# A change to a kernel

A Trainium2 kernel in Tile for eight cores. Each change is traced through the code before it is run; then its result is given, and at the end why.

## The inputs

From the reference program:

~~~python
D_MODEL = 1024
BATCH = 1
SEQ = 1024
DEPTH = 1
D_MIX = D_MODEL
GDN_HEADS = 4
GDN_HEAD_DIM = 128
GDN_WIDTH = GDN_HEADS * GDN_HEAD_DIM
POOL_WINDOWS = (2, 4, 8, 16)
POOL_GROUPS = len(POOL_WINDOWS)
POOL_WIDTH = D_MIX - GDN_WIDTH
POOL_GROUP_DIM = POOL_WIDTH // POOL_GROUPS
CONV_K = 4
CHUNK = 64
D_FF = ((8 * D_MODEL // 3 + 255) // 256) * 256
D_IN = 4 * GDN_WIDTH + 2 * GDN_HEADS + POOL_WIDTH
N_MOD = 9
EPS = 1e-6
kernel_name = "hybrid_gdn_pool_macaron_adaln"
_drawn_inputs = setup_float32
def setup_float32(seed: int = 0) -> dict:
    key = jax.random.key(0)
    ks = jax.random.split(key, 24)
    f32 = jnp.float32
    L, D = DEPTH, D_MODEL
    def nrm(k, shape, scale):
        return jax.random.normal(k, shape, f32) * scale
    def gain(k, shape):
        return 1.0 + 0.02 * jax.random.normal(k, shape, f32)
    dt = jnp.exp(jax.random.uniform(ks[11], (L, GDN_HEADS), f32, np.log(1e-3), np.log(1e-1)))
    return {
        "x": nrm(ks[0], (BATCH, SEQ, D), 1.0),
        "c": nrm(ks[1], (BATCH, D), 1.0),
        "w_ada": nrm(ks[2], (L, D, N_MOD * D), 0.5 * D ** -0.5),
        "b_ada": nrm(ks[3], (L, N_MOD * D), 0.01),
        "norm_ffn1": gain(ks[4], (L, D)),
        "ffn1_gate": nrm(ks[5], (L, D, D_FF), D ** -0.5),
        "ffn1_up": nrm(ks[6], (L, D, D_FF), D ** -0.5),
        "ffn1_down": nrm(ks[7], (L, D_FF, D), D_FF ** -0.5),
        "norm_mix": gain(ks[8], (L, D)),
        "w_in": nrm(ks[9], (L, D, D_IN), D ** -0.5),
        "conv_w": nrm(ks[10], (L, CONV_K, 3 * GDN_WIDTH), CONV_K ** -0.5),
        "a_log": jnp.log(jax.random.uniform(ks[12], (L, GDN_HEADS), f32, 1.0, 16.0)),
        "dt_bias": dt + jnp.log(-jnp.expm1(-dt)),
        "gdn_norm": gain(ks[13], (L, GDN_HEAD_DIM)),
        "pool_w": nrm(ks[14], (L, POOL_GROUPS, POOL_GROUP_DIM, POOL_GROUP_DIM), POOL_GROUP_DIM ** -0.5),
        "pool_scale": gain(ks[15], (L, POOL_WIDTH)),
        "w_out": nrm(ks[16], (L, D_MIX, D), D_MIX ** -0.5),
        "norm_ffn2": gain(ks[17], (L, D)),
        "ffn2_gate": nrm(ks[18], (L, D, D_FF), D ** -0.5),
        "ffn2_up": nrm(ks[19], (L, D, D_FF), D ** -0.5),
        "ffn2_down": nrm(ks[20], (L, D_FF, D), D_FF ** -0.5),
        "final_norm": gain(ks[21], (D,)),
    }
def setup_float32(seed=0):
    import zlib
    import numpy as np
    out = dict(_drawn_inputs(seed))
    spreads = {}
    factors = {'b_ada': 5.518,
     'norm_ffn1': 8.0,
     'norm_mix': 8.0,
     'a_log': 2.745,
     'gdn_norm': 38.744,
     'pool_scale': 28.714,
     'norm_ffn2': 40.699,
     'final_norm': 7.84}
    for name, (base, spread) in spreads.items():
        noise = np.random.default_rng([zlib.crc32(name.encode()), seed]).standard_normal(out[name].shape)
        drawn = base * np.exp(spread * noise) if base else spread * noise
        out[name] = __import__('jax').numpy.asarray(drawn.astype(out[name].dtype))
    for name, factor in factors.items():
        out[name] = (out[name] * factor).astype(out[name].dtype)
    return out
def setup_inputs():
    return {k: jnp.asarray(v).astype(jnp.bfloat16) for k, v in setup_float32(0).items()}
~~~

## The kernel

This version passes the check below. Parts that the changes do not touch are left out, as marked.

~~~python
import math
import concourse.bass as bass
from concourse import mybir
from concourse.libnrt import PhysicalAddress, get_dma_mask_from_physical, logical_to_physical_core_id
BF = mybir.dt.bfloat16
F32 = mybir.dt.float32
I32 = mybir.dt.int32
AF = mybir.ActivationFunctionType
ALU = mybir.AluOpType
AX = mybir.AxisListType
GROUPS = [list(range(8))]
ALL = ("core_a", "core_b", "hbm")
# ... lines 13 to 18 stand in the diff
KSTEPS = [[(3 * r + c, r) for r in range(7)] + ([(21, 7)] if c == 2 else []) for c in range(3)]
def input_shard_spec():
    return {"w_ada": (None, ALL, None), "c": (None, ALL)}
def kernel(tc, ins, outs):
    nc = tc.nc
    pid = nc.partition_id()
    with (
        tc.sbuf_pool(name="const", bufs=1) as cp,
        tc.sbuf_pool(name="big", bufs=1) as bp,
        tc.sbuf_pool(name="arena_w", bufs=1) as aw,
        tc.sbuf_pool(name="arena_p", bufs=1) as ap,
        tc.sbuf_pool(name="work", bufs=2) as wp,
# ... lines 31 to 33 left out
    ):
        _body(tc, nc, pid, ins, outs, cp, bp, aw, ap, wp, op, pp, pq)
def _body(tc, nc, pid, ins, outs, cp, bp, aw, ap, wp, op, pp, pq):
    def bank(name, dtype=F32):
        return pp.tile([128, 512 if dtype == F32 else 1024], dtype, tag="bank", name=name)
    def bank2(name, dtype=F32):
        return pq.tile([128, 512 if dtype == F32 else 1024], dtype, tag="bank2", name=name)
    def H(t, h):
        return t[:, h * 128:(h + 1) * 128]
    def pv(t, n):
        return t.rearrange("p (h t) -> p h t", h=n)
    def W(name, shape, dtype, offset):
        return aw.tile(shape, dtype, name=name, offset=offset)
    def P(name, shape, dtype, offset):
        return ap.tile(shape, dtype, name=name, offset=offset)
    def exchange(out, in_, **kw):
        with tc.collective(replica_groups=GROUPS, shared_outs=[out], sems=1) as cc:
            (recv,) = cc.sems
            inc = cc.remote_dma_broadcast_einops(out, in_, remote_sem=recv, **kw)
            cc.wait_inc(recv, inc, acquire=[out])
    def dep(later, earlier, sync=True):
        tc.add_manual_dep(later.ins, earlier.ins.name, mybir.DependencyInfo(
            mybir.DependencyClass.Sync if sync else mybir.DependencyClass.NoSync, mybir.DependencyReason.DATA), reason="order")
    tab = {"load": None, "users": []}
    def table(name):
        ld = nc.scalar.preload_act_table_set(name)
        for ins_ in tab["users"]:
            dep(ld, ins_, False)
        tab["load"], tab["users"] = ld, []
    def act_t(*a, **kw):
        ins_ = nc.scalar.activation(*a, **kw)
        dep(ins_, tab["load"], False)
        tab["users"].append(ins_)
        return ins_
    loads = []
    def load(out, in_, lag=3):
        ins_ = nc.sync.dma_start(out=out, in_=in_)
        if lag and len(loads) >= lag:
            dep(ins_, loads[-lag])
        loads.append(ins_)
        return ins_
# ... lines 75 to 81 stand in the diff
    nc.sync.dma_start(out=wadaA[:, 0:2048], in_=ins["w_ada"][0, :, 0:2048])
    load(xt[:, 2], xv[:, 2])
    load(xt[:, 3], xv[:, 3], 0)
# ... lines 85 to 97 stand in the diff
    nc.sync.dma_start(out=rowb[8:16, :], in_=ins["norm_ffn2"][0].rearrange("(a p) -> a p", p=128))
    nc.sync.dma_start(out=rowb[16:20, :], in_=ins["pool_scale"][0].rearrange("(a p) -> a p", p=128))
# ... lines 100 to 106 stand in the diff
    load(u1[:, 4:8], uv1[:, 4:8, bass.ds(off, 384)])
    xo = P("xo", [128, 1024], BF, 40448)
    load(xo[:], ins["x"][0, bass.ds(pid * 128, 128), :])
    xh = P("xh", [HL, 1024], BF, 42496)
    nc.sync.dma_start(out=xh[:], in_=ins["x"][0, bass.ds(hoff, HL), :])
    alog = cp.tile([128, 4], BF, name="alog")
    nc.sync.dma_start(out=alog[:], in_=ins["a_log"][0].partition_broadcast(128))
    dtb = cp.tile([128, 4], BF, name="dtb")
    nc.sync.dma_start(out=dtb[:], in_=ins["dt_bias"][0].partition_broadcast(128))
    load(wadaA[:, 2048:3584], ins["w_ada"][0, :, 2048:3584])
    load(wadaA[:, 3584:5120], ins["w_ada"][0, :, 3584:5120])
    wd1 = bp.tile([128, 22, 1024], BF, name="wd1", tag="wd")
    wdv = ins["ffn1_down"][0].rearrange("(g p) d -> p g d", p=128)
    for g in range(0, 22, 2):
        load(wd1[:, g:g + 2], wdv[:, g:g + 2])
    pw = bp.tile([128, 4, 128], BF, name="pw")
    load(pw[:], ins["pool_w"][0].rearrange("g i o -> i g o"))
    fnb = bp.tile([128, 1024], BF, name="fnb")
# ... lines 125 to 131 left out
    ident = cp.tile([128, 128], BF, name="ident")
# ... lines 133 to 135 left out
    epst = cp.tile([128, 1], F32, name="epst")
# ... lines 137 to 151 left out
    vec = cp.tile([128, 101], F32, name="vec")
    def modpart(lo, hi, nm, wada, base):
        n = hi - lo
        ps = bank("ps_mod" + nm)
# ... lines 156 to 161 left out
        exchange(every[:], part[:], repeat="R p f -> S p R f")
        return every, cpy
    def modsum(lo, hi, every):
        i1 = nc.vector.tensor_reduce(modc[:, lo:hi], every[:].rearrange("p r f -> p f r"), axis=AX.X, op=ALU.add)
        nc.vector.tensor_tensor(modc[:, lo:hi], modc[:, lo:hi], vec[:, lo:hi], op=ALU.add)
        return i1
    sc = cp.tile([128, 3, 8], F32, name="sc")
    def scales(i, m, v):
        nc.vector.tensor_scalar(sc[:, i], modc[:, m * 8:m * 8 + 8], 1.0, None, op0=ALU.add)
        return nc.vector.tensor_tensor(sc[:, i], sc[:, i], vec[:, v:v + 8], op=ALU.mult)
    def warm(n, after=None, bk=None):
        ps = (bk or bank)("warm")
        mm = after
        for _ in range(n):
            m1 = nc.tensor.matmul(ps[:, 0:256], lhsT=ones[:], rhs=wsrc[:], start=True, stop=True)
            if mm is not None:
# ... lines 178 to 210 stand in the diff
                    dep(i1, last["a"], False)
            else:
                i1 = nc.vector.scalar_tensor_tensor(junk[:], xt[:, i], 1.0, xt[:, i], op0=ALU.mult, op1=ALU.mult,
# ... lines 214 to 226 stand in the diff
        for k in range(8):
            ps = bank2("ps_tr", BF)
            for i in range(4):
                nc.tensor.transpose(ps[:, i * 128:(i + 1) * 128], xt[:, hf * 4 + i, k * 128:(k + 1) * 128], ident[:])
            dst = hT[:, k, hf * 512:(hf + 1) * 512]
            if k in (1, 4, 7):
                last["a"] = nc.scalar.activation(dst, ps[:, 0:512], AF.Identity, scale=sc[:, 0, k:k + 1], bias=modc[:, k:k + 1])
            else:
                last["v"] = nc.vector.tensor_scalar(dst, ps[:, 0:512], sc[:, 0, k:k + 1], modc[:, k:k + 1],
                                                    op0=ALU.mult, op1=ALU.add)
    norm_half(0)
    lastv = last["v"]
    def gate_up(gt, ut, rhs, width, nm, place, recvs):
# ... lines 240 to 242 left out
        def gate(c, hf):
            pgs[c] = bank("ps_g%d" % c)
# ... lines 245 to 269 left out
        for c in range(3):
            recvs.append(place("rc%s%d" % (nm, c), [128, 8, width], BF, 16384 + (3 + c) * 16 * width))
        with tc.collective(replica_groups=GROUPS, shared_outs=[r_[:] for r_ in recvs], sems=3) as cc:
            sems = cc.sems
            incs = []
            for c in range(3):
                gate(c, 1)
                up(c, 1)
                incs.append(cc.remote_dma_broadcast_einops(recvs[c][:], acts[c][:], remote_sem=sems[c],
                                                           rearrange="R p S f -> S p R f"))
                if c == 1:
                    cc.wait_inc(sems[0], incs[0], acquire=[recvs[0][:]])
            cc.wait_inc(sems[1], incs[1], acquire=[recvs[1][:]])
            cc.wait_inc(sems[2], incs[2], acquire=[recvs[2][:]])
    rc1 = []
    ffn1 = gate_up(g1, u1, lambda k, hf: hT[:, k, hf * 512:(hf + 1) * 512], TE, "1", P, rc1)
# ... lines 286 to 291 stand in the diff
    table("silu_and_others")
    trif = W("trif", [128, 128], F32, 1600)
    nc.gpsimd.memset(trif[:], 1.0)
    nc.gpsimd.affine_select(out=trif[:], in_=trif[:], compare_op=ALU.is_ge, fill=0.0, base=0,
                            pattern=[[1, 128]], channel_multiplier=-1)
    tri = cp.tile([128, 128], BF, name="tri")
    dep(nc.vector.tensor_copy(tri[:], trif[:]), lastv, False)
# ... lines 299 to 302 left out
    maskt = cp.tile([128, 128], F32, name="maskt")
    nc.gpsimd.memset(maskt[:], 0.0)
    nc.gpsimd.affine_select(out=maskt[:], in_=maskt[:], compare_op=ALU.is_ge, fill=-1e30, base=0,
                            pattern=[[1, 128]], channel_multiplier=-1)
    ii = W("ii", [128, 128], I32, 0)
    nc.gpsimd.iota(ii[:], pattern=[[0, 128]], base=0, channel_multiplier=1)
    jj = W("jj", [128, 128], I32, 512)
# ... lines 310 to 329 left out
    for g in range(4):
# ... lines 331 to 335 left out
        nc.vector.tensor_scalar(head, head, -1.0 / w, None, op0=ALU.add)
        nc.vector.tensor_scalar(head, head, flagn[:], 1.0 / w, op0=ALU.mult, op1=ALU.add)
    win = W("win", [128, 8, 2568], BF, 0)
    winv = ins["w_in"][0].rearrange("(k p) f -> p k f", p=128)
    for lo_, hi_ in ((2048, 2304), (512, 768), (768, 1024), (1024, 1280), (1280, 1536), (0, 256), (256, 512),
                     (1536, 1792), (1792, 2048), (2304, 2568)):
        for k in (0, 4):
            load(win[:, k:k + 4, lo_:hi_], winv[:, k:k + 4, lo_:hi_])
    next(ffn1)
    xoT = op.tile([128, 8, TE], BF, name="xoT")
    hm = cp.tile([128, 2, 8], F32, name="hm")
    everyb, _ = modpart(16, 40, "b", wadaA, 0)
# ... lines 348 to 354 stand in the diff
    for q in range(2):
        ps = bank2("ps_xo", BF)
        for k in range(4):
            nc.tensor.transpose(ps[:, k * 128:(k + 1) * 128], xo[:, (4 * q + k) * 128:(4 * q + k + 1) * 128], ident[:])
        nc.vector.tensor_copy(xoT[:, 4 * q:4 * q + 4, HL:TE], ps[:, 0:512].rearrange("p (k t) -> p k t", t=128))
    ps = bank2("ps_xh", BF)
    for k in range(8):
        nc.tensor.transpose(ps[:, k * HL:(k + 1) * HL], xh[:, k * 128:(k + 1) * 128], ident[0:HL, 0:HL])
    nc.vector.tensor_copy(xoT[:, :, 0:HL], ps[:, 0:8 * HL].rearrange("p (k t) -> p k t", t=HL))
    next(ffn1, None)
    table("natural_log_exp_and_others")
    JB = [(0, 3), (3, 6), (6, 8)]
    dps = [bank("ps_d%d" % b) for b in range(3)]
    for c in range(2):
        for n, (g, r) in enumerate(KSTEPS[c]):
            for b, (j0, j1) in enumerate(JB):
                for j in range(j0, j1):
                    nc.tensor.matmul(dps[b][:, (j - j0) * TE:(j - j0 + 1) * TE],
# ... lines 373 to 384 left out
    def norm_T(xT, w, si, shift, out, nm):
        ps = bank("ps_n" + nm)
        for j0, j1 in JB:
            sq = wp.tile([128, 3 * TE], BF, name="sqn")
            nc.scalar.activation(sq[:, 0:(j1 - j0) * w], xT[:, j0:j1].rearrange("p j t -> p (j t)"), AF.Square)
            for j in range(j0, j1):
                mm = nc.tensor.matmul(ps[:, 0:w], lhsT=ones[:], rhs=sq[:, (j - j0) * w:(j - j0 + 1) * w], start=j == 0, stop=j == 7)
# ... lines 392 to 411 left out
    h2T = op.tile([128, 8, TE], BF, name="h2T")
# ... lines 413 to 442 left out
    ps = bank2("ps_ba")
# ... lines 444 to 463 left out
    def project(ch, bk, ev=None):
        ps = bk("ps_pj%d" % ch)
        for m in range(2):
            for k in range(8):
                nc.tensor.matmul(ps[:, m * PRE:(m + 1) * PRE], lhsT=win[:, k, (ch + m) * 128:(ch + m + 1) * 128],
                                 rhs=h2T[:, k, TE - PRE:TE], start=(m == 0 and k == 0), stop=(m == 1 and k == 7))
        src = ps[:, 0:2 * PRE].rearrange("p (m t) -> p m t", t=PRE)
        nc.vector.tensor_scalar(pre[:, ch:ch + 2, 0:4], src[:, :, 0:4], flag[:], None, op0=ALU.mult)
        (ev or nc.scalar.copy)(pre[:, ch:ch + 2, 4:PRE], src[:, :, 4:PRE])
    def conv(ch, bk, dst, n):
        ps = bk("ps_cv%d" % ch)
        for h in range(n):
            for t in range(4):
                nc.tensor.matmul(H(ps, h), lhsT=diag[:, t * 12 + ch + h], rhs=pre[:, ch + h, t + 1:t + 129],
                                 start=(h == 0 and t == 0), stop=(h == n - 1 and t == 3))
        th = wp.tile([128, 512], F32, name="ri")
        act_t(th[:, 0:n * 128], ps[:, 0:n * 128], AF.Tanh, scale=0.5)
        nc.vector.scalar_tensor_tensor(dst, th[:, 0:n * 128], 1.0, ps[:, 0:n * 128], op0=ALU.add, op1=ALU.mult)
    kS = P("kS", [128, 512], BF, 24672)
    qS = P("qS", [128, 512], BF, 25696)
# ... lines 484 to 488 left out
    ps = bank2("ps_gc")
# ... lines 490 to 493 left out
    tt = cp.tile([128, 12], F32, name="tt")
# ... lines 495 to 499 left out
    pgc = bank2("ps_gcb")
# ... lines 501 to 505 left out
    Lm = P("Lm", [128, 7, 512], BF, 30208)
# ... lines 507 to 511 left out
    DT, Dn, psG = [None, None], [None, None], [None, None]
    idb = ident[:].unsqueeze(1).to_broadcast([128, 2, 128])
    for p in range(2):
        sq = wp.tile([128, 256], BF, name="sqk")
        nc.scalar.activation(sq[:], kS[:, p * 256:(p + 1) * 256], AF.Square)
        psG[p] = bank("ps_G")
        for m in range(2):
            nc.tensor.matmul(H(psG[p], m), lhsT=H(kS, 2 * p + m), rhs=H(kS, 2 * p + m), start=m == 0, stop=False)
        for m in range(2):
            nc.tensor.matmul(psG[p][:, 256 + m:257 + m], lhsT=H(sq, m), rhs=ones[:, 0:1], start=False, stop=m == 1)
        dn = wp.tile([128, 256], F32, name="dn")
        for m in range(2):
            h = 2 * p + m
            nc.vector.scalar_tensor_tensor(H(dn, m), H(pgc, h), tt[:, h:h + 1], maskn[:], op0=ALU.subtract, op1=ALU.add)
        act_t(decn[:, p * 256:(p + 1) * 256], dn[:], AF.Exp, scale=-1.0)
    for p in range(2):
        h2 = slice(2 * p, 2 * p + 2)
        nc.vector.tensor_scalar(ssk[:, h2], psG[p][:, 256:258], 4.0 * EPS, None, op0=ALU.add)
        nc.vector.reciprocal(rk2[:, h2], ssk[:, h2])
        nc.vector.tensor_tensor(brk2[:, h2], rk2[:, h2], beta[:, h2], op=ALU.mult)
# ... lines 532 to 538 stand in the diff
        for m in range(2):
            nc.tensor.transpose(H(ps, m), H(Lm[:, 0], 2 * p + m), ident[:])
        Dn[p] = wp.tile([128, 256], BF, name="Dn%d" % p)
# ... lines 542 to 573 stand in the diff
        src = wadaB1[:, j * 128:(j + 1) * 128] if j < 16 else wadaB2[:, (j - 16) * 128:(j - 15) * 128]
        nc.tensor.matmul(ps[:, j:j + 1], lhsT=src, rhs=cs[:], start=True, stop=True)
    partc = cp.tile([128, n], F32, name="partc")
    nc.vector.tensor_copy(partc[:], ps[:, 0:n])
    everyc = cp.tile([128, 8, n], F32, name="everyc")
    exchange(everyc[:], partc[:], repeat="R p f -> S p R f")
    modsum(40, 72, everyc)
    scales(2, 7, 88)
    pT = P("pT", [128, 4, TE], F32, 27744)
    for q in range(2):
        ps = bank2("ps_p")
        for m in range(2):
            for k in range(8):
                col = 2056 + (2 * q + m) * 128
                nc.tensor.matmul(ps[:, m * TE:(m + 1) * TE], lhsT=win[:, k, col:col + 128],
                                 rhs=h2T[:, k, :], start=(m == 0 and k == 0), stop=(m == 1 and k == 7))
        nc.scalar.copy(pT[:, 2 * q:2 * q + 2, :], ps[:, 0:2 * TE].rearrange("p (m t) -> p m t", t=TE))
# ... lines 591 to 595 left out
    lo = 0
    pooled = wp.tile([128, 512], F32, name="ri")[:].rearrange("p (g t) -> p g t", t=128)
# ... lines 598 to 607 left out
    ps = bank2("ps_kn", BF)
    for h in range(4):
        nc.tensor.transpose(H(ps, h), H(kS, h), ident[:])
    for h in range(4):
        nc.vector.tensor_scalar(kd[:, h], H(ps, h), et[:, 8 + h:9 + h], None, op0=ALU.mult)
        nc.scalar.activation(ruw[:, h, 128:256], H(ps, h), AF.Identity, scale=bege[:, h:h + 1])
    rka = cp.tile([128, 4], F32, name="rka")
    rkb = cp.tile([128, 4], F32, name="rkb")
    nc.vector.tensor_scalar(rka[:].bitcast(I32), ssk[:].bitcast(I32), -0.5, float(0x5F3759DF), op0=ALU.mult, op1=ALU.add)
    for _ in range(3):
        nc.vector.tensor_tensor(rkb[:], rka[:], rka[:], op=ALU.mult)
        nc.vector.scalar_tensor_tensor(rkb[:], rkb[:], -0.5, ssk[:], op0=ALU.mult, op1=ALU.mult)
        nc.vector.scalar_tensor_tensor(rka[:], rkb[:], 1.5, rka[:], op0=ALU.add, op1=ALU.mult)
    nc.vector.scalar_tensor_tensor(rka[:], rka[:], 0.5, beta[:], op0=ALU.mult, op1=ALU.mult)
    for p in range(2):
        project(8 + 2 * p, bank2)
    conv(8, bank2, vS[:], 4)
    ps = bank2("ps_vn", BF)
    for h in range(4):
        nc.tensor.transpose(H(ps, h), H(vS, h), ident[:])
    for h in range(4):
        nc.scalar.activation(ruw[:, h, 0:128], H(ps, h), AF.Identity, scale=rka[:, h:h + 1])
# ... lines 630 to 667 stand in the diff
    cc = cm.__enter__()
    sem1, sem2 = cc.sems
    u = op.tile([128, 4, 128], BF, name="u")
    wn = op.tile([128, 4, 128], BF, name="wn")
    send1 = op.tile([128, 8, 192], BF, name="send1")
    s1v = send1[:].rearrange("p (h t) c -> p h t c", t=2)
    for p in range(2):
        h2 = slice(2 * p, 2 * p + 2)
        ps = bank("ps_uw")
        for m in range(2):
            nc.tensor.matmul(ps[:, m * 256:(m + 1) * 256], lhsT=H(DT[p], m), rhs=ruw[:, 2 * p + m], start=m == 0, stop=m == 1)
        pw_ = ps[:].rearrange("p (m c) -> p m c", c=256)
        nc.vector.tensor_scalar(wn[:, h2], pw_[:, :, 128:256], -1.0, None, op0=ALU.mult)
        nc.scalar.copy(u[:, h2], pw_[:, :, 0:128])
        ps = bank("ps_AB")
        for m in range(2):
            nc.tensor.matmul(H(ps, m), lhsT=ident[:], rhs=cdi[:, 2 * p + m], start=m == 0, stop=False)
        for m in range(2):
            nc.tensor.matmul(H(ps, m), lhsT=wn[:, 2 * p + m], rhs=kd[:, 2 * p + m], start=False, stop=False)
        for m in range(2):
            lastab = nc.tensor.matmul(H(ps, 2 + m), lhsT=kd[:, 2 * p + m], rhs=u[:, 2 * p + m], start=False, stop=m == 1)
        nc.scalar.copy(s1v[:, h2, 0, 0:128], pv(ps[:, 0:256], 2))
        nc.vector.tensor_copy(s1v[:, h2, 1, 0:128], pv(ps[:, 0:256], 2))
# ... lines 691 to 696 stand in the diff
        dep(mm, lastab, False)
# ... lines 698 to 712 stand in the diff
                w_half(m, b)
# ... lines 714 to 739 stand in the diff
    nc.vector.memset(epsq[:], 512.0 * EPS * EPS)
    og = wp.tile([128, 512], F32, name="ri")
    for p in range(2):
        pp_ = slice(p * 256, (p + 1) * 256)
        pso = bank("ps_o")
        for m in range(2):
            dep(nc.tensor.matmul(H(pso, m), lhsT=u[:, 2 * p + m], rhs=H(inT, 2 * p + m), start=m == 0, stop=False), prev, False)
        for m in range(2):
            h = 2 * p + m
            nc.tensor.matmul(H(pso, m), lhsT=recv2[:, 2 * h:2 * h + 2].rearrange("p a b -> p (a b)"), rhs=H(qp, h),
                             start=False, stop=m == 1)
        sq = wp.tile([128, 256], BF, name="sqk")
        nc.scalar.activation(sq[:], pso[:, 0:256], AF.Square)
        ps = bank("ps_on")
        nc.tensor.matmul(ps[:, 0:256], lhsT=ones[:], rhs=sqq[:, pp_], start=True, stop=False)
        laston = nc.tensor.matmul(ps[:, 0:256], lhsT=ones[:], rhs=sq[:], start=False, stop=True)
        ro = wp.tile([128, 256], F32, name="dn")
        act_t(ro[:], ps[:, 0:256], AF.Ln, scale=1.0 / 128, bias=epsq[:])
# ... lines 758 to 764 stand in the diff
    warm(12, laston)
    w_out((0, 1))
    x2T = P("x2T", [128, 8, 128], F32, 16384)
    for b in range(2):
        for j in range(4):
            for m in (2, 3):
                nc.tensor.matmul(H(wps[b], j), lhsT=wo[:, m, (4 * b + j) * 128:(4 * b + j + 1) * 128], rhs=mix[:, m],
                                 start=False, stop=(j == 3 and m == 3))
        for j in range(4):
            d = 4 * b + j
            if d in (1, 4, 6):
                t_ = P("x2s%d" % d, [128, 128], F32, 23552 + 512 * d)
                nc.scalar.activation(t_[:], H(wps[b], j), AF.Identity, scale=modc[:, 40 + d:41 + d])
                nc.gpsimd.tensor_tensor(x2T[:, d], t_[:], x1T[:, d, HL:TE], op=ALU.add)
            else:
                nc.vector.scalar_tensor_tensor(x2T[:, d], H(wps[b], j), modc[:, 40 + d:41 + d], x1T[:, d, HL:TE],
                                               op0=ALU.mult, op1=ALU.add)
# ... lines 782 to 784 left out
    for q in range(2):
        ps = bank("ps_x2")
        for k in range(4):
            mm = nc.tensor.transpose(H(ps, k), x2T[:, 4 * q + k], identf[:])
            dep(mm, last["nm"], False)
        dep(nc.scalar.copy(x2n[:, q * 512:(q + 1) * 512], ps[:]), last["na"], False)
    hinc = [cc.remote_dma_broadcast_einops(hall[q][:], h3[:, 4 * q:4 * q + 4].rearrange("p k t -> p (k t)"),
                                           remote_sem=cc.sems[q], repeat="R p f -> S p R f") for q in range(2)]
    for q in range(2):
        cc.wait_inc(cc.sems[q], hinc[q], acquire=[hall[q][:]])
# ... lines 795 to 799 left out
    for nm, wt, bk in (("g", gl, bank), ("u", ul, bank2)):
        for b, n in ((0, 4), (1, 2)):
            ps = lps[nm, b] = bk("ps_l" + nm)
            for m in range(n):
                for k in range(8):
                    i_ = 4 * b + m
                    mm = nc.tensor.matmul(H(ps, m), lhsT=wt[:, k, i_ * 128:(i_ + 1) * 128], rhs=h3[:, k],
                                          start=(m == 0 and k == 0), stop=(m == n - 1 and k == 7))
                    nmm += 1
                    if nmm == 48:
                        gatemm = mm
    for b, n in ((0, 4), (1, 2)):
        sg = wp.tile([128, 512], BF, name="sg")
        act_t(sg[:, 0:n * 128], lps["g", b][:, 0:n * 128], AF.Silu)
# ... lines 814 to 816 left out
    m8d = P("m8d", [128, 8, 128], BF, 26624)
    for k in range(8):
        dep(nc.vector.tensor_scalar(m8d[:, k], ident[:], hm[:, 1, k:k + 1], None, op0=ALU.mult), last["nv"], False)
    m8b = P("m8b", [128, 1024], F32, 28672)
    for q in range(2):
        ps = bank("ps_m8")
        nc.tensor.matmul(ps[:], lhsT=ones[:], rhs=m8d[:, 4 * q:4 * q + 4].rearrange("p k t -> p (k t)"),
                         start=True, stop=True)
        nc.vector.tensor_copy(m8b[:, q * 512:(q + 1) * 512], ps[:])
    wdb = W("wdb", [128, 12, 1024], BF, 16384)
    for n, g in enumerate([8, 10, 12, 14, 1, 3, 5, 7, 9, 11, 13, 15]):
        wrow[g] = wdb[:, n]
        ld = load(wdb[:, n], wdv2[:, g])
# ... lines 830 to 841 stand in the diff
    for c in range(2):
        for hf in range(2):
            pg, pu = bank("ps_g"), bank2("ps_u")
            for ps, wt in ((pg, g2), (pu, u2)):
                for k in range(8):
                    nc.tensor.matmul(ps[:], lhsT=wt[:, k, c * 128:(c + 1) * 128], rhs=hv[k // 4][:, 4 * hf:4 * hf + 4, k % 4, :],
                                     start=k == 0, stop=k == 7)
            sg = wp.tile([128, 512], BF, name="sg")
            act_t(sg[:], pg[:], AF.Silu)
            nc.vector.tensor_tensor(act2[c][:, 4 * hf:4 * hf + 4].rearrange("p s t -> p (s t)"), sg[:], pu[:], op=ALU.mult)
        incs.append(cc.remote_dma_broadcast_einops(rc2[c][:], act2[c][:], remote_sem=sems[c], rearrange="R p S f -> S p R f"))
    for c in range(2):
        cc.wait_inc(sems[c], incs[c], acquire=[rc2[c][:]])
    table("natural_log_exp_and_others")
    def route(arm, src, dst):
        base = arm.logical - arm.logical % 8
        a, b = (logical_to_physical_core_id(base + r, arm.node_id_4) for r in (src, dst))
        return PhysicalAddress.from_phys(b, node_id=arm.node_id_4), get_dma_mask_from_physical(a, b)
    def to_rank0(dst, src, sem):
        for arm in tc.SwitchCoreId([mybir.EngineType.Pool]):
            me = arm.logical % 8
            if me:
                to, mask = route(arm, me, 0)
                cc.remote_dma(dst(me), src, remote_sem=sem, pid=to.pnc, routing_id=to.rid, dma_engine_mask=mask)
# ... lines 866 to 872 stand in the diff
    for q, a in ((0, 0), (1, 0), (0, 1), (1, 1), (2, 0), (2, 1), (3, 0), (3, 1)):
        qs = slice(COLS[q], COLS[q + 1])
        wq = COLS[q + 1] - COLS[q]
        yq = yps[q][:, 0:wq]
        st = (st0, st1)[a]
        for n, (lt, g) in enumerate(st):
            mm = nc.tensor.matmul(yq, lhsT=lt, rhs=wrow[g][:, qs], start=(a == 0 and n == 0), stop=(a == 1 and n == 7))
            if n == 0 and prev is not None:
                dep(mm, prev, False)
        prev = mm
        if a == 0:
            continue
        nc.vector.tensor_tensor(x3[:, qs], yq, m8b[:, qs], op=ALU.mult)
        nc.vector.tensor_tensor(x3[:, qs], x3[:, qs], x2n[:, qs], op=ALU.add)
# ... lines 887 to 908 stand in the diff
~~~

## The check

Each version is built for the chip and then run in the instruction-level simulator with its race detector on. The run must end, and the outputs must be finite and agree with the reference within bounds. A version can fail by a data race, a semaphore race, a deadlock, NaN or inf, wrong values, a read of memory that it has not written, or a refusal by the build. The simulator fills memory that was never written with NaN and refuses most reads of bytes that still belong to an earlier tile. Tile gives a tile its slot at its first write; tiles of one tag take their slots in the order in which the code first writes them, while other ready work may be reordered; a deadlock over slots is found when the kernel is built.

## Change 1, to the kernel above

~~~diff
--- before.py
+++ after.py
@@ -13,6 +13,8 @@
 EPS = 1e-6
 HL = 16
 TE = 128 + HL
+OW = 1026
+SENDS = ((0, 640), (640, 896), (896, OW))
 COLS = [0, 320, 640, 896, 1024]
 DIAGS = [t * 12 + b + h for b in (4, 8, 0) for h in range(4) for t in range(4)]
 PRE = 132
@@ -75,7 +77,7 @@
     table("natural_log_exp_and_others")
     c_sb = cp.tile([128, 1], BF, name="c_sb")
     nc.sync.dma_start(out=c_sb[:], in_=ins["c"][:].rearrange("o p -> p o"))
-    xt = bp.tile([128, 8, 1024], BF, name="xt", tag="xt")
+    xt = bp.tile([128, 8 * OW], BF, name="xt", tag="xt")[:, 0:8192].rearrange("p (i d) -> p i d", d=1024)
     xv = ins["x"][0].rearrange("(i p) d -> p i d", p=128)
     load(xt[:, 0:2], xv[:, 0:2])
     wadaA = P("wadaA", [128, 5120], BF, 30208)
@@ -85,13 +87,6 @@
     rowa = cp.tile([128, 128], BF, name="rowa")
     nc.sync.dma_start(out=rowa[0:72, :], in_=ins["b_ada"][0].rearrange("(a p) -> a p", p=128))
     nc.sync.dma_start(out=rowa[72:80, :], in_=ins["norm_ffn1"][0].rearrange("(a p) -> a p", p=128))
-    off = nc.s_assert_within(pid * 384 - ((pid + 1) // 8) * 256, 0, 2432, skip_runtime_bounds_check_because="pid is in 0..7")
-    hoff = nc.s_assert_within(pid * 128 - HL + ((8 - pid) // 8) * HL, 0, 1008, skip_runtime_bounds_check_because="pid is in 0..7")
-    gv1 = ins["ffn1_gate"][0].rearrange("(k p) f -> p k f", p=128)
-    uv1 = ins["ffn1_up"][0].rearrange("(k p) f -> p k f", p=128)
-    g1 = bp.tile([128, 8, 384], BF, name="g1", tag="gw")
-    u1 = bp.tile([128, 8, 384], BF, name="u1", tag="uw")
-    load(g1[:, 0:4], gv1[:, 0:4, bass.ds(off, 384)], 0)
     rowb = cp.tile([32, 128], BF, name="rowb")
     nc.vector.memset(rowb[:], 0.0)
     nc.sync.dma_start(out=rowb[0:8, :], in_=ins["norm_mix"][0].rearrange("(a p) -> a p", p=128))
@@ -100,7 +95,13 @@
     nc.sync.dma_start(out=rowb[20:21, :], in_=ins["gdn_norm"][:])
     crow = cp.tile([48, 128], BF, name="crow")
     nc.sync.dma_start(out=crow[:], in_=ins["conv_w"][0].rearrange("t (c p) -> (t c) p", p=128))
-    early = [load(g1[:, 4:8], gv1[:, 4:8, bass.ds(off, 384)], 0)]
+    off = nc.s_assert_within(pid * 384 - ((pid + 1) // 8) * 256, 0, 2432, skip_runtime_bounds_check_because="pid is in 0..7")
+    hoff = nc.s_assert_within(pid * 128 - HL + ((8 - pid) // 8) * HL, 0, 1008, skip_runtime_bounds_check_because="pid is in 0..7")
+    gv1 = ins["ffn1_gate"][0].rearrange("(k p) f -> p k f", p=128)
+    uv1 = ins["ffn1_up"][0].rearrange("(k p) f -> p k f", p=128)
+    g1 = bp.tile([128, 8, 384], BF, name="g1", tag="gw")
+    u1 = bp.tile([128, 8, 384], BF, name="u1", tag="uw")
+    early = [load(g1[:, q:q + 4], gv1[:, q:q + 4, bass.ds(off, 384)], 0) for q in (0, 4)]
     load(xt[:, 4:6], xv[:, 4:6])
     load(xt[:, 6:8], xv[:, 6:8])
     load(u1[:, 0:4], uv1[:, 0:4, bass.ds(off, 384)])
@@ -178,33 +179,26 @@
                 dep(m1, mm, False)
             mm = m1
         return mm
-    warm(26)
+    warm(22)
     everya, cpya = modpart(0, 16, "a", wadaA, 0)
-    dep(early[0], cpya)
+    for ld in early:
+        dep(ld, cpya)
     pst = bank("ps_rows", BF)
     nc.tensor.transpose(pst[:, 0:80], rowa[0:80, :], ident[0:80, 0:80])
     nc.vector.tensor_copy(vec[:, 0:80], pst[:, 0:80])
-    pst = bank("ps_rowb", BF)
-    nc.tensor.transpose(pst[:, 0:21], rowb[0:21, :], ident[0:21, 0:21])
-    nc.vector.tensor_copy(vec[:, 80:101], pst[:, 0:21])
-    pst = bank("ps_crow", BF)
-    nc.tensor.transpose(pst[:, 0:48], crow[:], ident[0:48, 0:48])
-    cw = cp.tile([128, 48], F32, name="cw")
-    nc.vector.tensor_copy(cw[:], pst[:, 0:48])
     ss = cp.tile([128, 8], F32, name="ss")
-    sh3 = cp.tile([128, 2], F32, name="sh3")
+    sh3 = cp.tile([128, 2, 2], F32, name="sh3")
     rs = cp.tile([128, 8], F32, name="rs")
     hT = P("hT", [128, 8, 1024], BF, 0)
     last = {}
     def norm_half(hf):
-        s4 = slice(hf * 4, hf * 4 + 4)
         for i in range(hf * 4, hf * 4 + 4):
             junk = W("junk%d" % i, [128, 1024], BF, 4096 + 2048 * (i % 4))
-            if i == 3:
-                nc.scalar.activation(junk[:, 0:512], xt[:, i, 0:512], AF.Square, accum_out=sh3[:, 0:1])
+            if hf == 0 and i >= 2:
+                nc.scalar.activation(junk[:, 0:512], xt[:, i, 0:512], AF.Square, accum_out=sh3[:, i - 2, 0:1])
                 nc.vector.scalar_tensor_tensor(junk[:, 512:1024], xt[:, i, 512:1024], 1.0, xt[:, i, 512:1024],
-                                               op0=ALU.mult, op1=ALU.mult, accum_out=sh3[:, 1:2])
-                nc.vector.tensor_tensor(ss[:, 3:4], sh3[:, 0:1], sh3[:, 1:2], op=ALU.add)
+                                               op0=ALU.mult, op1=ALU.mult, accum_out=sh3[:, i - 2, 1:2])
+                nc.vector.tensor_tensor(ss[:, i:i + 1], sh3[:, i - 2, 0:1], sh3[:, i - 2, 1:2], op=ALU.add)
             elif i % 2 == 0:
                 i1 = nc.scalar.activation(junk[:], xt[:, i], AF.Square, accum_out=ss[:, i:i + 1])
                 if hf == 1:
@@ -214,13 +208,13 @@
                                                     accum_out=ss[:, i:i + 1])
                 if hf == 1:
                     dep(i1, last["v"], False)
-        act_t(rs[:, s4], ss[:, s4], AF.Ln, scale=1.0 / 1024, bias=epst[:])
-        act_t(rs[:, s4], rs[:, s4], AF.Exp, scale=-0.5)
-        for i in range(hf * 4, hf * 4 + 4):
-            if hf == 0 and i % 2:
-                nc.scalar.activation(xt[:, i], xt[:, i], AF.Copy, scale=rs[:, i:i + 1])
-            else:
-                nc.vector.tensor_scalar(xt[:, i], xt[:, i], rs[:, i:i + 1], None, op0=ALU.mult)
+            grp = {0: {1: (0, 2), 2: (2, 3), 3: (3, 4)}, 1: {7: (4, 8)}}[hf].get(i)
+            if grp:
+                gs = slice(*grp)
+                act_t(rs[:, gs], ss[:, gs], AF.Ln, scale=1.0 / 1024, bias=epst[:])
+                act_t(rs[:, gs], rs[:, gs], AF.Exp, scale=-0.5)
+                for n in range(*grp):
+                    nc.vector.tensor_scalar(xt[:, n], xt[:, n], rs[:, n:n + 1], None, op0=ALU.mult)
         if hf == 0:
             modsum(0, 16, everya)
             scales(0, 1, 72)
@@ -286,6 +280,13 @@
     next(ffn1)
     norm_half(1)
     lastv = last["v"]
+    pst = bank("ps_rowb", BF)
+    nc.tensor.transpose(pst[:, 0:21], rowb[0:21, :], ident[0:21, 0:21])
+    nc.vector.tensor_copy(vec[:, 80:101], pst[:, 0:21])
+    pst = bank("ps_crow", BF)
+    nc.tensor.transpose(pst[:, 0:48], crow[:], ident[0:48, 0:48])
+    cw = cp.tile([128, 48], F32, name="cw")
+    nc.vector.tensor_copy(cw[:], pst[:, 0:48])
     nega = cp.tile([128, 4], F32, name="nega")
     dep(act_t(nega[:], alog[:], AF.Exp), last["a"], False)
     nc.vector.tensor_scalar(nega[:], nega[:], -1.0, None, op0=ALU.mult)
@@ -348,7 +349,7 @@
     modsum(16, 40, everyb)
     scales(1, 4, 80)
     nc.vector.tensor_scalar(hm[:, 0], modc[:, 16:24], 0.5, None, op0=ALU.mult)
-    dw = bp.tile([128, 8192], BF, name="dw", tag="xt")
+    dw = bp.tile([128, 8 * OW], BF, name="dw", tag="xt")
     diag = dw[:, 0:6144].rearrange("p (t c) -> p t c", c=128)
     for n, t in enumerate(DIAGS):
         (nc.vector if n % 4 == 0 else nc.gpsimd).tensor_scalar(diag[:, t], ident[:], cw[:, t:t + 1], 0.0, op0=ALU.mult, op1=ALU.add)
@@ -532,7 +533,7 @@
         for m in range(2):
             h = 2 * p + m
             nc.vector.scalar_tensor_tensor(H(M, h), H(psG[p], m), brk2[:, h:h + 1], H(decn, h), op0=ALU.mult, op1=ALU.mult)
-        for b in range(3):
+        for b in range(1):
             nc.vector.tensor_tensor(pv(Lm[:, b, p * 256:(p + 1) * 256], 2), pv(M[:, p * 256:(p + 1) * 256], 2),
                                     lmask[:, b].unsqueeze(1).to_broadcast([128, 2, 128]), op=ALU.mult)
         ps = bank("ps_L0", BF)
@@ -542,32 +543,40 @@
         nc.vector.tensor_tensor(pv(Dn[p][:], 2), idb, pv(Lm[:, 0, p * 256:(p + 1) * 256], 2), op=ALU.subtract)
         DT[p] = wp.tile([128, 256], BF, name="DT%d" % p)
         nc.vector.tensor_tensor(pv(DT[p][:], 2), idb, pv(ps[:, 0:256], 2), op=ALU.subtract)
-    for b in range(3, 7):
+    for b in range(1, 7):
         for p in range(2):
             lastl = nc.gpsimd.tensor_tensor(pv(Lm[:, b, p * 256:(p + 1) * 256], 2), pv(M[:, p * 256:(p + 1) * 256], 2),
                                     lmask[:, b].unsqueeze(1).to_broadcast([128, 2, 128]), op=ALU.mult)
+    chain = [None]
+    def seq(mm):
+        if chain[0] is not None:
+            dep(mm, chain[0], False)
+        chain[0] = mm
     for b in range(1, 7):
+        psy = []
         for p in range(2):
             ps = bank("ps_Y")
             for m in range(2):
-                nc.tensor.matmul(H(ps, m), lhsT=H(Lm[:, b], 2 * p + m), rhs=H(DT[p], m), start=m == 0, stop=m == 1)
+                seq(nc.tensor.matmul(H(ps, m), lhsT=H(Lm[:, b], 2 * p + m), rhs=H(DT[p], m), start=m == 0, stop=m == 1))
+            psy.append(ps)
+        for p in range(2):
             pd = bank("ps_D")
             if b < 6:
                 for m in range(2):
                     nc.tensor.matmul(H(pd, 2 + m), lhsT=ident[:], rhs=H(Dn[p], m), start=m == 0, stop=False)
             Y = wp.tile([128, 256], BF, name="Y%d" % p)
-            nc.scalar.activation(Y[:], ps[:, 0:256], AF.Copy, scale=-1.0)
+            nc.scalar.activation(Y[:], psy[p][:, 0:256], AF.Copy, scale=-1.0)
             for m in range(2):
-                nc.tensor.matmul(H(pd, m), lhsT=H(Dn[p], m), rhs=H(Y, m), start=(b == 6 and m == 0), stop=(b == 6 and m == 1))
+                seq(nc.tensor.matmul(H(pd, m), lhsT=H(Dn[p], m), rhs=H(Y, m), start=(b == 6 and m == 0), stop=(b == 6 and m == 1)))
             if b < 6:
                 for m in range(2):
-                    nc.tensor.matmul(H(pd, 2 + m), lhsT=H(Y, m), rhs=H(Dn[p], m), start=False, stop=m == 1)
+                    seq(nc.tensor.matmul(H(pd, 2 + m), lhsT=H(Y, m), rhs=H(Dn[p], m), start=False, stop=m == 1))
             old = DT[p]
             DT[p] = wp.tile([128, 256], BF, name="DT%d" % p)
             nc.vector.tensor_tensor(DT[p][:], pd[:, 0:256], old[:], op=ALU.add)
             if b < 6:
                 Dn[p] = wp.tile([128, 256], BF, name="Dn%d" % p)
-                nc.scalar.copy(Dn[p][:], pd[:, 256:512])
+                (nc.scalar.copy if p == 0 else nc.vector.tensor_copy)(Dn[p][:], pd[:, 256:512])
     n = 32
     ps = bank2("ps_modc")
     for j in range(n):
@@ -630,38 +639,6 @@
     cdi = P("cdi", [128, 4, 128], BF, 23648)
     for h in range(4):
         nc.gpsimd.tensor_scalar(cdi[:, h], ident[:], et[:, 4 + h:5 + h], 0.0, op0=ALU.mult, op1=ALU.add)
-    for p in range(2):
-        project(2 * p, bank2)
-    conv(0, bank2, qS[:], 4)
-    zg = P("zg", [128, 512], BF, 19552)
-    ps = bank2("ps_z")
-    for m in range(4):
-        for k in range(8):
-            nc.tensor.matmul(H(ps, m), lhsT=win[:, k, 1536 + m * 128:1536 + (m + 1) * 128],
-                             rhs=h2T[:, k, HL:TE], start=(m == 0 and k == 0), stop=(m == 3 and k == 7))
-    th = wp.tile([128, 512], F32, name="ri")
-    act_t(th[:], ps[:], AF.Tanh, scale=0.5)
-    nc.vector.scalar_tensor_tensor(zg[:], th[:], 1.0, ps[:], op0=ALU.add, op1=ALU.mult)
-    gcol = cp.tile([128, 1], F32, name="gcol")
-    nc.vector.tensor_scalar(gcol[:], vec[:, 100:101], 0.5, None, op0=ALU.mult)
-    dect = P("dect", [128, 512], BF, 22624)
-    for p in range(2):
-        dn = wp.tile([128, 256], F32, name="dn")
-        for m in range(2):
-            h = 2 * p + m
-            nc.vector.scalar_tensor_tensor(H(dn, m), H(pgc, h), tt[:, h:h + 1], maskt[:], op0=ALU.subtract, op1=ALU.add)
-        act_t(dect[:, p * 256:(p + 1) * 256], dn[:], AF.Exp)
-    egcb = P("egcb", [128, 512], BF, 20576)
-    act_t(egcb[:], pgc[:], AF.Exp)
-    qdT = W("qdT", [128, 512], BF, 2048)
-    nc.vector.tensor_tensor(qdT[:], qS[:], egcb[:], op=ALU.mult)
-    ps = bank2("ps_KQ")
-    for h in range(4):
-        nc.tensor.matmul(H(ps, h), lhsT=H(kS, h), rhs=H(qS, h), start=h == 0, stop=h == 3)
-    inT = W("inT", [128, 512], BF, 4096)
-    nc.vector.tensor_tensor(inT[:], ps[:], dect[:], op=ALU.mult)
-    sqq = W("sqq", [128, 512], BF, 5120)
-    nc.scalar.activation(sqq[:], qS[:], AF.Square, scale=0.128)
     recv1 = P("recv1", [128, 8, 192], BF, 41472)
     recv2 = P("recv2", [128, 8, 64], BF, 44544)
     cm = tc.collective(replica_groups=GROUPS, shared_outs=[recv1[:], recv2[:]], sems=2)
@@ -691,6 +668,20 @@
         (nc.scalar.copy if p == 0 else nc.vector.tensor_copy)(
             send1[:, 4 * p:4 * p + 4, 128:192], ps[:, 256:512].rearrange("p (s v) -> p s v", v=64))
     inc1 = cc.remote_dma_broadcast_einops(recv1[:], send1[:], remote_sem=sem1, rearrange="R p S f -> S p R f")
+    for p in range(2):
+        project(2 * p, bank2)
+    conv(0, bank2, qS[:], 4)
+    dect = P("dect", [128, 512], BF, 22624)
+    for p in range(2):
+        dn = wp.tile([128, 256], F32, name="dn")
+        for m in range(2):
+            h = 2 * p + m
+            nc.vector.scalar_tensor_tensor(H(dn, m), H(pgc, h), tt[:, h:h + 1], maskt[:], op0=ALU.subtract, op1=ALU.add)
+        act_t(dect[:, p * 256:(p + 1) * 256], dn[:], AF.Exp)
+    egcb = P("egcb", [128, 512], BF, 20576)
+    act_t(egcb[:], pgc[:], AF.Exp)
+    qdT = W("qdT", [128, 512], BF, 2048)
+    nc.vector.tensor_tensor(qdT[:], qS[:], egcb[:], op=ALU.mult)
     ps = bank2("ps_pw")
     for g in range(4):
         mm = nc.tensor.matmul(H(ps, g), lhsT=pw[:, g], rhs=pld[:, g], start=g == 0, stop=g == 3)
@@ -698,15 +689,16 @@
     mix = op.tile([128, 8, 128], BF, name="mix")
     for g in range(4):
         nc.scalar.activation(mix[:, 4 + g], H(ps, g), AF.Identity, scale=vec[:, 96 + g:97 + g])
-    psq = bank2("ps_Q")
+    ps = bank2("ps_KQ")
     for h in range(4):
-        nc.tensor.matmul(H(psq, h), lhsT=ident[:], rhs=H(qdT, h), start=h == 0, stop=False)
-    for h in range(4):
-        nc.tensor.matmul(H(psq, h), lhsT=wn[:, h], rhs=H(inT, h), start=False, stop=h == 3)
-    qp = W("qp", [128, 512], BF, 6144)
-    nc.scalar.copy(qp[:], psq[:])
-    table("natural_log_exp_and_others")
-    wps = [bank2("ps_w0"), bank2("ps_w1")]
+        nc.tensor.matmul(H(ps, h), lhsT=H(kS, h), rhs=H(qS, h), start=h == 0, stop=h == 3)
+    inT = W("inT", [128, 512], BF, 4096)
+    nc.vector.tensor_tensor(inT[:], ps[:], dect[:], op=ALU.mult)
+    sqq = W("sqq", [128, 512], BF, 5120)
+    nc.scalar.activation(sqq[:], qS[:], AF.Square, scale=0.128)
+    gcol = cp.tile([128, 1], F32, name="gcol")
+    nc.vector.tensor_scalar(gcol[:], vec[:, 100:101], 0.5, None, op0=ALU.mult)
+    wps = []
     def w_out(ms):
         for m in ms:
             for b in range(2):
@@ -714,26 +706,60 @@
     def w_half(m, b, after=None):
         for j in range(4):
             mm = nc.tensor.matmul(H(wps[b], j), lhsT=wo[:, m, (4 * b + j) * 128:(4 * b + j + 1) * 128], rhs=mix[:, m],
-                                  start=(j == 0 and m == 4), stop=False)
+                                  start=(j == 0 and m == (5, 4)[b]), stop=False)
             if after is not None:
                 dep(mm, after, False)
                 after = mm
         return mm
-    pool_part = [(m, b) for m in (4, 5, 6, 7) for b in range(2)]
-    for m, b in pool_part[:2]:
-        prev = w_half(m, b)
+    zg = P("zg", [128, 512], BF, 19552)
+    pz = bank2("ps_z")
+    psq = bank2("ps_Q")
+    qp = W("qp", [128, 512], BF, 6144)
+    def z_part(m, after):
+        for k in range(8):
+            mm = nc.tensor.matmul(H(pz, m), lhsT=win[:, k, 1536 + m * 128:1536 + (m + 1) * 128],
+                                  rhs=h2T[:, k, HL:TE], start=(m == 0 and k == 0), stop=(m == 3 and k == 7))
+            dep(mm, after, False)
+            after = mm
+        if m == 3:
+            th = wp.tile([128, 512], F32, name="ri")
+            act_t(th[:], pz[:], AF.Tanh, scale=0.5)
+            nc.vector.scalar_tensor_tensor(zg[:], th[:], 1.0, pz[:], op0=ALU.add, op1=ALU.mult)
+        return after
+    def q_part(after):
+        for h in range(4):
+            mm = nc.tensor.matmul(H(psq, h), lhsT=ident[:], rhs=H(qdT, h), start=h == 0, stop=False)
+            dep(mm, after, False)
+            after = mm
+        for h in range(4):
+            mm = nc.tensor.matmul(H(psq, h), lhsT=wn[:, h], rhs=H(inT, h), start=False, stop=h == 3)
+            dep(mm, after, False)
+            after = mm
+        nc.scalar.copy(qp[:], psq[:])
+        table("natural_log_exp_and_others")
+        return after
+    prev = None
     S = W("S", [128, 8, 64], BF, 10240)
     nc.vector.memset(S[:, 0], 0.0)
     cc.wait_inc(sem1, inc1, acquire=[recv1[:]])
     nc.gpsimd.tensor_copy(S[:, 1], recv1[:, 0, 128:192])
     for c in range(1, 7):
         ps = bank("ps_S")
-        dep(nc.tensor.matmul(ps[:, 0:64], lhsT=ident[:], rhs=recv1[:, c, 128:192], start=True, stop=False), prev, False)
+        mm = nc.tensor.matmul(ps[:, 0:64], lhsT=ident[:], rhs=recv1[:, c, 128:192], start=True, stop=False)
+        if prev is not None:
+            dep(mm, prev, False)
         lasts = nc.tensor.matmul(ps[:, 0:64], lhsT=recv1[:, c, 0:128], rhs=recv1[:, 0, 128:192] if c == 1 else S[:, c], start=False, stop=True)
         nc.vector.tensor_copy(S[:, c + 1], ps[:, 0:64])
-        prev = w_half(*pool_part[1 + c], lasts)
+        if c <= 4:
+            prev = z_part(c - 1, lasts)
+        elif c == 5:
+            prev = q_part(lasts)
+        else:
+            wps.extend([bank2("ps_w0"), bank2("ps_w1")])
+            prev = w_half(4, 0, w_half(5, 0, lasts))
     inc2 = cc.remote_dma_broadcast_einops(recv2[:], S[:], remote_sem=sem2, rearrange="R p S f -> S p R f")
-    prev = warm(8, prev)
+    for m, b in ((6, 0), (7, 0), (4, 1), (5, 1), (6, 1), (7, 1)):
+        prev = w_half(m, b, prev)
     cc.wait_inc(sem2, inc2, acquire=[recv2[:]])
     cm.__exit__(None, None, None)
     epsq = cp.tile([128, 1], F32, name="epsq")
@@ -758,7 +784,7 @@
         act_t(ro[:], ro[:], AF.Exp, scale=-0.5)
         nc.vector.scalar_tensor_tensor(og[:, pp_], pso[:, 0:256], gcol[:], zg[:, pp_], op0=ALU.mult, op1=ALU.mult)
         nc.vector.tensor_tensor(mix[:, 2 * p:2 * p + 2].rearrange("p h t -> p (h t)"), og[:, pp_], ro[:], op=ALU.mult)
-    oall = bp.tile([128, 8, 1024], BF, name="oall", tag="xt")
+    oall = bp.tile([128, 8 * OW], BF, name="oall", tag="xt")[:].rearrange("p (r d) -> p r d", d=OW)
     hall = [W("hall%d" % q, [128, 8, 512], BF, 8192 * q) for q in range(2)]
     cm = tc.collective(replica_groups=GROUPS, shared_outs=[hall[0][:], hall[1][:]], sems=2)
     cc = cm.__enter__()
@@ -830,12 +856,10 @@
         if n < 3:
             dep(ld, gatemm)
     hv = [h_[:].rearrange("p r (k t) -> p r k t", t=128) for h_ in hall]
-    dep(nc.gpsimd.memset(oall[:].rearrange("p r d -> p (r d)").bitcast(F32), 0.0), gatemm)
-    rfall = cp.tile([128, 8], F32, name="rfall")
-    nc.gpsimd.memset(rfall[:], 0.0)
+    dep(nc.gpsimd.memset(oall.rearrange("p r d -> p (r d)").bitcast(F32), 0.0), gatemm)
     act2 = [P("act2%d" % c, [128, 8, 128], BF, 32768 + 2048 * c) for c in range(2)]
     rc2 = [P("rc2%d" % c, [128, 8, 128], BF, 36864 + 2048 * c) for c in range(2)]
-    cm = tc.collective(replica_groups=GROUPS, shared_outs=[rc2[0][:], rc2[1][:], oall[:], rfall[:]], sems=3)
+    cm = tc.collective(replica_groups=GROUPS, shared_outs=[rc2[0][:], rc2[1][:], oall], sems=3)
     cc = cm.__enter__()
     sems = cc.sems
     incs = []
@@ -866,7 +890,7 @@
     yps = [bank("ps_y%d" % q) for q in range(4)]
     s2 = cp.tile([128, 4], F32, name="s2")
     x3 = P("x3", [128, 1024], F32, 8192)
-    x3g = P("x3g", [128, 1024], BF, 12288)
+    x3g = P("x3g", [128, OW], BF, 12288)
     st0 = [(actl[:, i_], 16 + i_) for i_ in range(6)] + [(rc2[0][:, r], 2 * r) for r in range(8)]
     st1 = [(rc2[1][:, r], 2 * r + 1) for r in range(8)]
     prev = None
@@ -887,22 +911,21 @@
         junk = bank2("junk2")
         nc.scalar.activation(junk[:, 0:wq], x3[:, qs], AF.Square, accum_out=s2[:, q:q + 1])
         nc.vector.tensor_tensor(x3g[:, qs], x3[:, qs], fnb[:, qs], op=ALU.mult)
-    rf = cp.tile([128, 1], F32, name="rf")
-    nc.vector.tensor_reduce(rf[:], s2[:], axis=AX.X, op=ALU.add)
-    act_t(rf[:], rf[:], AF.Ln, scale=1.0 / 1024, bias=epst[:])
-    act_t(rf[:], rf[:], AF.Exp, scale=-0.5)
-    for q in range(4):
-        to_rank0(lambda me: oall[:, me, COLS[q]:COLS[q + 1]], x3g[:, COLS[q]:COLS[q + 1]], sems[2])
-    to_rank0(lambda me: rfall[:, me:me + 1], rf[:], sems[2])
+    rf = x3g[:, 1024:OW].bitcast(F32)
+    nc.vector.tensor_reduce(rf, s2[:], axis=AX.X, op=ALU.add)
+    act_t(rf, rf, AF.Ln, scale=1.0 / 1024, bias=epst[:])
+    act_t(rf, rf, AF.Exp, scale=-0.5)
+    for lo, hi in SENDS:
+        to_rank0(lambda me: oall[:, me, lo:hi], x3g[:, lo:hi], sems[2])
     for arm in tc.SwitchCoreId([mybir.EngineType.Pool]):
         if arm.logical % 8 == 0:
-            total = 5 * sum(bin(route(arm, r, 0)[1]).count("1") for r in range(1, 8))
-            cc.wait_inc(sems[2], total, acquire=[oall[:], rfall[:]])
+            total = len(SENDS) * sum(bin(route(arm, r, 0)[1]).count("1") for r in range(1, 8))
+            cc.wait_inc(sems[2], total, acquire=[oall])
     cm.__exit__(None, None, None)
     ov = outs[0][0].rearrange("(r p) d -> p r d", p=128)
     fo = P("fo", [128, 8, 1024], BF, 16384)
-    nc.vector.tensor_scalar(fo[:, 0], x3g[:], rf[:], None, op0=ALU.mult)
+    nc.vector.tensor_scalar(fo[:, 0], x3g[:, 0:1024], rf, None, op0=ALU.mult)
     nc.sync.dma_start(out=ov[:, 0], in_=fo[:, 0])
     for r in range(1, 8):
-        nc.vector.tensor_scalar(fo[:, r], oall[:, r], rfall[:, r:r + 1], None, op0=ALU.mult)
+        nc.vector.tensor_scalar(fo[:, r], oall[:, r, 0:1024], oall[:, r, 1024:OW].bitcast(F32), None, op0=ALU.mult)
         nc.sync.dma_start(out=ov[:, r], in_=fo[:, r])
~~~

### Trace

1. The hunks in order.
 - Constants OW = 1026 and SENDS.
 - xt becomes 8·OW wide, viewed as 8×1024.
 - The g1 loads move behind crow; both now depend on cpya.
 - warm drops from 26 to 22.
 - The rowb and crow transposes (tag "bank") move after norm_half(1).
 - norm_half runs Ln/Exp per group; sh3 is now [128,2,2].
 - dw is widened (tag "xt").
 - Lm blocks 1 and 2 move to GpSimd.
 - Both Y products come before the D products, under a seq chain; one Dn copy moves to VectorE.
 - Project q, dect, egcb, qdT, KQ, inT and sqq move behind the first send; z, Q and the w_out halves move into the state loop (tag "bank2").
 - rf and rfall fold into x3g and oall; there are three sends instead of five.

2. Early loads. Does the wait on cpya block its own producer? modpart(0, 16) uses wadaA[:, 0:2048], and its load and c_sb are issued ahead of the g1 loads. Nothing it visibly needs stands behind them; lines 156 to 161 are left out. The first use of g1 comes after norm_half(0).

3. Moved transposes. vec[:, 80:101] is now written after norm_half(1). norm_half(0) calls scales(0, 1, 72), which reads vec 72..79 from the rowa transpose, still in place. The first printed readers of the later columns are scales(1, 4, 80) and, for cw, the DIAGS loop, both after the move. These reads have their writer.

4. norm_half(0), by trip.
 - i=0: ScalarE writes ss 0.
 - i=1: VectorE writes ss 1, then group (0,2) scales xt 0 and 1.
 - i=2: both sh3[:,0] halves are summed into ss 2, then group (2,3).
 - i=3: the same with sh3[:,1], then group (3,4).
 - In half 1 only i=7 triggers, with (4,8).
 Every ss column is written before its Ln.

5. Triangular solve. For b=1 the "bank" first writes run Y0, Y1, D0, D1. yps needs four "bank" tiles live at once, so the pool has at least four slots. At b=2, Y0 can take a slot freed once the scaled Y copy is made. The chain runs Y0, Y1, D0, D1; the next Y0 needs DT[0] from D0, earlier in the chain. At b=6 there is no identity product and the start flag moves to Y's m=0. In the other trips start falls on the identity product at column 256; columns 0..255 in the same bank then overwrite on cleared bits, as the Trainium skill's PSUM page describes. That product is outside seq, but it and the later writes name one tile, and Tile tracks those accesses. No cycle here.

6. w_out halves. Bank 0 starts at m=5: `w_half(4, 0, w_half(5, 0, lasts))` evaluates the inner call first, and `m == (5, 4)[b]` puts start there. Bank 1 starts at m=4. The list then covers (6,0), (7,0) and m=4..7 for b=1: each of eight pairs once. wps is filled at c=6, before the first call.

7. Activation table. Tanh for z is traced at c=4, and `table("natural_log_exp_and_others")` inside q_part at c=5. The load depends on every earlier user, so the table is not switched under the tanh.

8. Arena W under the moved reads. `win = W("win", [128, 8, 2568], BF, 0)` covers 8·2568·2 = 41088 bytes, 0..41088. Among the tiles written inside that range are qdT 2048..3072, inT 4096..5120, sqq 5120..6144, qp 6144..7168 and S 10240..11264. Before the change, every printed read of win, the z product last, stood ahead of all five. Now z_part reads `lhsT=win[:, k, 1536 + m * 128:...]` from inside the state loop, after `S = W("S", [128, 8, 64], BF, 10240)` and `nc.vector.memset(S[:, 0], 0.0)`.

9. Do the actual bytes clash? A win row is 5136 bytes. The z columns 1536..2047 of row k lie at 5136k+3072 .. 5136k+4096: k=0 at 3072..4096, k=1 at 8208..9232, k=2 at 13344..14368. None meets the five tiles, so plain memory would keep the weights. That does not settle it: space is handed over per tile. A tile's release depends on all its accessors, and win is one tile with z_part's matmuls among them. A first write to S, qdT or inT must therefore wait until win as a whole is released.

10. The dependencies, run by hand.
 - c=1: the product uses recv1 only, since `recv1[:, 0, 128:192] if c == 1`. z_part(0) follows it and can run. The result goes to S[:, 2], and `memset(S[:, 0])` and `S[:, 1]` are also writes of S. All wait for win's release.
 - c=2: the matmul reads `S[:, c]` = S[:, 2], so it waits for S.
 - z_part(1, lasts): its first matmul carries `dep(mm, after, False)` on c=2's last matmul, so it waits as well.
 - c=4: z_part(3) waits on the c=4 product, which reads S[:, 4].
 - win's release waits for z_part(1), (2) and (3).
 Thus S's first write → win's release → z_part(1) → c=2 matmul → S[:, 2] → S's first write. The cycle closes whatever the schedule.

11. Could NoSync make the dependency harmless? It is still an ordering edge among TensorE instructions: z_part(1) must be placed after the c=2 matmul. That matmul has a true data dependency on S. Dropping the semaphore does not remove the order, so the ring stays.

12. qdT, inT and sqq have the same wait on win. The z matmuls do not read them, so alone they would only be delayed to c=4; q_part at c=5 comes after that. The S ring is the one that cannot open.

13. Bank2 along the loop: pz, psq, w0, w1 are first written in declared order, after ps_pw and ps_KQ. ps_KQ is read by the inT product, itself waiting on win, so it holds a slot; this adds pressure only. The pool sizes are in left-out lines.

14. The tail. x3g is 2052 bytes at 12288; rf sits at 14336, a multiple of 4. The last send (896, 1026) carries rf after the Exp. oall is 8·1026 bf16, an even count for the F32 memset; each scale lies at r·2052+2048, also a multiple of 4. The wait total uses len(SENDS) = 3, matching three to_rank0 calls. xt, dw and oall share a tag and all have 16416 bytes. The sizes, offsets and counts of this part are consistent.

15. Weighing. The riskiest change is reading win late while S occupies part of its range. Step 10 gives a cycle certain on every schedule, which slot assignment meets at build, before any simulated value exists. If the release were finer than the whole tile, the bytes of step 9 would leave nothing wrong; that is the remaining doubt. The forecast is a deadlock.

Verdict before the run: it deadlocks (chance of passing: 12 in 100).

### Result

The version deadlocked.

~~~text
concourse.bass_interp.DeadlockException: Deadlock detected!
Tile S_1723 (needed by I-1724, InstMemset from kernel.py::743) is waiting for a slot of tag 'offset=10240 bytes=1024 bufs=1 align_bytes=32' of pool 'arena_w' (bufs=1); live tiles on the bytes of that tag's free slots: win_504.
Tile sqq_1715 (needed by I-1716, InstActivation from kernel.py::698) is waiting for a slot of tag 'offset=5120 bytes=1024 bufs=1 align_bytes=32' of pool 'arena_w' (bufs=1); live tiles on the bytes of that tag's free slots: win_504.
Tile qdT_1696 (needed by I-1697, InstTensorTensor from kernel.py::684) is waiting for a slot of tag 'offset=2048 bytes=1024 bufs=1 align_bytes=32' of pool 'arena_w' (bufs=1); live tiles on the bytes of that tag's free slots: win_504.
Tile inT_1713 (needed by I-1714, InstTensorTensor from kernel.py::696) is waiting for a slot of tag 'offset=4096 bytes=1024 bufs=1 align_bytes=32' of pool 'arena_w' (bufs=1); live tiles on the bytes of that tag's free slots: win_504.
If tiles on the same bytes must be live at the same time, give one of them other bytes, for example with offset= or a larger ring window.
Core 0, ins I-1741, InstMatmult from kernel.py::751 deadlocked waiting for instruction I-1730, InstTensorCopy from kernel.py::752 to complete in instruction I-1741
Core 0, ins I-1742, InstTensorCopy from kernel.py::752 deadlocked waiting for instruction I-1741, InstMatmult from kernel.py::751 to complete in instruction I-1742
Core 0, ins I-1743, InstMatmult from kernel.py::720 deadlocked waiting for instruction I-1741, InstMatmult from kernel.py::751 to start in instruction I-1743
Core 0, ins I-1744, InstMatmult from kernel.py::720 deadlocked waiting for instruction I-1743, InstMatmult from kernel.py::720 to start in instruction I-1744
Core 0, ins I-1745, InstMatmult from kernel.py::720 deadlocked waiting for instruction I-1744, InstMatmult from kernel.py::720 to start in instruction I-1745
[cut]
~~~

## Why change 1 failed

Another version passed the same check. Against the failing version:

~~~diff
--- before.py
+++ after.py
@@ -680,7 +680,7 @@
         act_t(dect[:, p * 256:(p + 1) * 256], dn[:], AF.Exp)
     egcb = P("egcb", [128, 512], BF, 20576)
     act_t(egcb[:], pgc[:], AF.Exp)
-    qdT = W("qdT", [128, 512], BF, 2048)
+    qdT = P("qdT", [128, 512], BF, 21600)
     nc.vector.tensor_tensor(qdT[:], qS[:], egcb[:], op=ALU.mult)
     ps = bank2("ps_pw")
     for g in range(4):
@@ -692,9 +692,9 @@
     ps = bank2("ps_KQ")
     for h in range(4):
         nc.tensor.matmul(H(ps, h), lhsT=H(kS, h), rhs=H(qS, h), start=h == 0, stop=h == 3)
-    inT = W("inT", [128, 512], BF, 4096)
+    inT = P("inT", [128, 512], BF, 37376)
     nc.vector.tensor_tensor(inT[:], ps[:], dect[:], op=ALU.mult)
-    sqq = W("sqq", [128, 512], BF, 5120)
+    sqq = P("sqq", [128, 512], BF, 27744)
     nc.scalar.activation(sqq[:], qS[:], AF.Square, scale=0.128)
     gcol = cp.tile([128, 1], F32, name="gcol")
     nc.vector.tensor_scalar(gcol[:], vec[:, 100:101], 0.5, None, op0=ALU.mult)
@@ -714,7 +714,7 @@
     zg = P("zg", [128, 512], BF, 19552)
     pz = bank2("ps_z")
     psq = bank2("ps_Q")
-    qp = W("qp", [128, 512], BF, 6144)
+    qp = P("qp", [128, 512], BF, 28768)
     def z_part(m, after):
         for k in range(8):
             mm = nc.tensor.matmul(H(pz, m), lhsT=win[:, k, 1536 + m * 128:1536 + (m + 1) * 128],
@@ -739,7 +739,7 @@
         table("natural_log_exp_and_others")
         return after
     prev = None
-    S = W("S", [128, 8, 64], BF, 10240)
+    S = P("S", [128, 8, 64], BF, 30208)
     nc.vector.memset(S[:, 0], 0.0)
     cc.wait_inc(sem1, inc1, acquire=[recv1[:]])
     nc.gpsimd.tensor_copy(S[:, 1], recv1[:, 0, 128:192])
@@ -916,7 +916,7 @@
     act_t(rf, rf, AF.Ln, scale=1.0 / 1024, bias=epst[:])
     act_t(rf, rf, AF.Exp, scale=-0.5)
     for lo, hi in SENDS:
-        to_rank0(lambda me: oall[:, me, lo:hi], x3g[:, lo:hi], sems[2])
+        to_rank0(lambda me: oall[:, me, lo:hi].bitcast(F32), x3g[:, lo:hi].bitcast(F32), sems[2])
     for arm in tc.SwitchCoreId([mybir.EngineType.Pool]):
         if arm.logical % 8 == 0:
             total = len(SENDS) * sum(bin(route(arm, r, 0)[1]).count("1") for r in range(1, 8))
~~~

`win` is an `arena_w` tile at offset 0 and holds 8·2568·2 = 41088 bytes. `S = W("S", [128, 8, 64], BF, 10240)` needs 10240..11264 of that range. Change 1 moved the z products, which read `win`, into the state loop through `z_part`.

The ring:
- The first write of S, memset I-1724, waits for `win_504` to be released.
- The release waits for all accessors of `win`, including `z_part(1)` to `z_part(3)`.
- `z_part(1)`, likely I-1743 and on, must start after the c=2 product I-1741.
- I-1741 reads `S[:, 2]`, which the copy I-1730 writes, and that copy needs S to have its slot.

The deciding rule is in the message: "live tiles on the bytes of that tag's free slots: win_504". A slot is handed over by the whole tile, even though the z columns (3072..4096, 8208..9232, 13344..14368 and so on) miss S.

`S = P("S", [128, 8, 64], BF, 30208)` breaks the ring and is a cure. The bytes belong to `Lm` (30208..37376), whose last printed reads precede the loop. Moving qdT, inT and sqq into the other arena ends the other three reported waits. In the kernel before change 1 the z product stood ahead of S and those three.

On a chip. The build stops while the instructions are being ordered, so no program exists and nothing reaches a chip.

The trace in hindsight. The forecast was right, by the real cause. Step 10 decided it; step 9 supplied the rule of whole-tile release.

Two false steps. Step 1: "z, Q and the w_out halves move into the state loop". Of the eight halves, two stood before the loop and six inside it (`pool_part[1 + c]`); now two run at c=6 and six follow the second send. In the same step, only the load of `g1[:, 0:4]` moves behind crow; the load of `g1[:, 4:8]` already stood there.

Step 5: "yps needs four "bank" tiles live at once". A tile gets its slot at its first write, and the order (0,0), (1,0), (0,1), (1,1), (2,0) reads out the first two `yps` tiles before the third is written in code order, so this list needs only two slots. The interleaved sums in `dps` show at least three. The finding of no cycle there does not need four, since each Y tile is freed by its scaled copy.

The result settles the doubt in step 15 about finer release, and the NoSync question of step 11: I-1743 waits for I-1741 "to start". Step 12, that qdT, inT and sqq alone would only be delayed, fits the code but was not run.

Steps 2 and 13 leaned on left-out lines. In step 13, `wps` keeps two bank2 tiles live, so at least two slots exist. The tail in step 14 was not run in the failing version. The passing version also moves `qp` and sends the tail as F32 words; the message reports neither, and whether the bf16 sends would have passed was not shown.

To carry over. When a change moves reads of a large arena tile later, list every tile placed on any of its bytes and check whether a moved read is ordered after something that needs one of those tiles. The whole tile stays live until its last reader, whichever bytes that reader touches.
